# A change to a kernel

A Trainium2 kernel in Tile for eight cores. Each change is traced through the code before it is run; then its result is given, and at the end why.

## The inputs

From the reference program:

~~~python
D_MODEL = 2048
BATCH = 1
SEQ = 256
DEPTH = 1
GRID_W = 64
CTX_LEN = 256
EPS = 1e-6
POOL_GROUPS = 4
POOL_WINDOWS = (2, 4, 8, 16)
POOL_W = D_MODEL // 2
POOL_GC = POOL_W // POOL_GROUPS
POOL_OUT = D_MODEL // POOL_GROUPS
FOUR_GROUPS = 4
FOUR_W = D_MODEL // 2
FOUR_GC = FOUR_W // FOUR_GROUPS
D_SSD = D_MODEL
HEAD_DIM = 64
SSD_HEADS = D_SSD // HEAD_DIM
SSD_GROUPS = 4
HEADS_PER_GROUP = SSD_HEADS // SSD_GROUPS
D_STATE = 128
CONV_W = 5
CHUNK = 128
D_FF = ((8 * D_MODEL // 3 + 255) // 256) * 256
XBC = D_SSD + 2 * SSD_GROUPS * D_STATE
SSD_IN = XBC + 2 * SSD_HEADS
Z_OFF = SSD_IN
POOL_OFF = Z_OFF + D_SSD
FOUR_OFF = POOL_OFF + POOL_W
GATE_OFF = FOUR_OFF + FOUR_W
N_IN = GATE_OFF + 3 * D_MODEL
kernel_name = "hybrid_pool_fourier_ssd_prefix_dit"
_drawn_inputs = setup_float32
def setup_float32(seed: int = 0) -> dict:
    key = jax.random.key(0)
    ks = jax.random.split(key, 26)
    f32 = jnp.float32
    nrm = lambda k, shape, s: jax.random.normal(k, shape, f32) * s
    dt0 = jnp.exp(jax.random.uniform(ks[12], (DEPTH, 2, SSD_HEADS), f32, math.log(1e-3), math.log(1e-1)))
    return {
        "x": nrm(ks[0], (BATCH, SEQ, D_MODEL), 1.0),
        "c": nrm(ks[1], (BATCH, D_MODEL), 1.0),
        "ctx": nrm(ks[2], (BATCH, CTX_LEN, D_MODEL), 1.0),
        "c_ctx": nrm(ks[3], (D_MODEL,), 1.0),
        "w_ada": nrm(ks[4], (DEPTH, D_MODEL, 6 * D_MODEL), 0.5 * D_MODEL ** -0.5),
        "b_ada": nrm(ks[5], (DEPTH, 6 * D_MODEL), 0.01),
        "norm_mix_w": 1.0 + nrm(ks[6], (DEPTH, D_MODEL), 0.05),
        "norm_ffn_w": 1.0 + nrm(ks[7], (DEPTH, D_MODEL), 0.05),
        "w_in": nrm(ks[8], (DEPTH, D_MODEL, N_IN), D_MODEL ** -0.5),
        "conv_w": nrm(ks[9], (DEPTH, CONV_W, XBC), CONV_W ** -0.5),
        "conv_b": nrm(ks[10], (DEPTH, XBC), 0.01),
        "a_log": jnp.log(jax.random.uniform(ks[11], (DEPTH, 2, SSD_HEADS), f32, 1.0, 16.0)),
        "dt_bias": dt0 + jnp.log(-jnp.expm1(-dt0)),
        "d_skip": 1.0 + nrm(ks[13], (DEPTH, SSD_HEADS), 0.1),
        "ssd_norm_w": 1.0 + nrm(ks[14], (DEPTH, D_SSD), 0.05),
        "w_ssd_out": nrm(ks[15], (DEPTH, D_SSD, D_MODEL), D_SSD ** -0.5),
        "w_pool": nrm(ks[16], (DEPTH, POOL_GROUPS, POOL_GC, POOL_OUT), POOL_GC ** -0.5),
        "pool_scale": 1.0 + nrm(ks[17], (DEPTH, D_MODEL), 0.05),
        "w_fourier": nrm(ks[18], (DEPTH, FOUR_W, D_MODEL), FOUR_W ** -0.5),
        "w_out": nrm(ks[19], (DEPTH, D_MODEL, D_MODEL), D_MODEL ** -0.5),
        "w_ffn_gate": nrm(ks[20], (DEPTH, D_MODEL, D_FF), D_MODEL ** -0.5),
        "w_ffn_up": nrm(ks[21], (DEPTH, D_MODEL, D_FF), D_MODEL ** -0.5),
        "w_ffn_down": nrm(ks[22], (DEPTH, D_FF, D_MODEL), D_FF ** -0.5),
        "final_norm_w": 1.0 + nrm(ks[23], (D_MODEL,), 0.05),
    }
def setup_float32(seed=0):
    import zlib
    import numpy as np
    out = dict(_drawn_inputs(seed))
    spreads = {}
    factors = {'ctx': 5.477,
     'c_ctx': 5.234,
     'b_ada': 4.558,
     'norm_mix_w': 3.438,
     'norm_ffn_w': 3.723,
     'conv_b': 59.61,
     'd_skip': 200.0,
     'ssd_norm_w': 23.834,
     'pool_scale': 6.794}
    for name, (base, spread) in spreads.items():
        noise = np.random.default_rng([zlib.crc32(name.encode()), seed]).standard_normal(out[name].shape)
        drawn = base * np.exp(spread * noise) if base else spread * noise
        out[name] = __import__('jax').numpy.asarray(drawn.astype(out[name].dtype))
    for name, factor in factors.items():
        out[name] = (out[name] * factor).astype(out[name].dtype)
    return out
def setup_inputs():
    return {k: jnp.asarray(v).astype(jnp.bfloat16) for k, v in setup_float32(0).items()}
~~~

## The kernel

This version passes the check below. Parts that the changes do not touch are left out, as marked.

~~~python
import numpy as np
import ml_dtypes
from concourse import mybir
import concourse.bass as bass
BF = mybir.dt.bfloat16
F32 = mybir.dt.float32
ACT = mybir.ActivationFunctionType
ALU = mybir.AluOpType
ET = mybir.EngineType
RG = [list(range(8))]
EPS = 1e-6
CORE = ("core_a", "core_b", "hbm")
def input_shard_spec():
    return {
        "w_ssd_out": (None, None, CORE),
        "w_fourier": (None, None, CORE),
        "w_out": (None, None, CORE),
        "w_ffn_gate": (None, None, CORE),
        "w_ffn_up": (None, None, CORE),
        "w_ffn_down": (None, CORE, None),
    }
def _box(n, w):
    i = np.arange(n)
    lo = np.clip(i - w // 2, 0, n)
    hi = np.clip(i + (w - w // 2), 0, n)
    m = np.zeros((n, n))
    for r in range(n):
        m[r, lo[r]:hi[r]] = 1.0 / (hi[r] - lo[r])
    return m
def _constants():
    b16 = ml_dtypes.bfloat16
    t = np.arange(128)
    U = (t[:, None] <= t[None, :]).astype(np.float32)
    L = (t[:, None] >= t[None, :]).astype(np.float32)
    tri = np.concatenate([U, np.ones((128, 128), np.float32), L], axis=1).astype(b16)
    a = 2 * np.pi * np.outer(np.arange(256), np.arange(256)) / 256
    C, S = np.cos(a) / 16, np.sin(a) / 16
# ... lines 38 to 48 left out
    selc = np.zeros((128, 8), np.float32)
# ... lines 50 to 52 left out
    return tri, np.eye(128).astype(b16), kc, cc, selc.astype(b16)
def bc(ap, axis, shape):
    return ap.unsqueeze(axis).to_broadcast(shape)
def kernel(tc, ins, outs):
    nc = tc.nc
    PE, V, A, G = nc.tensor, nc.vector, nc.scalar, nc.gpsimd
    out = outs[0]
    tri_c, id_c, kc_c, cc_c, selc_c = [nc.inline_tensor(c, name=n) for c, n in zip(_constants(), ("k_tri", "k_id", "k_kc", "k_cc", "k_selc"))]
    pid = nc.sync.partition_id()
    pidA = nc.scalar.partition_id()
    grp = pid // 2
    grpP = nc.tensor.partition_id() // 2
    loads = []
    held = []
    sizes = []
    def after(later, earlier, why):
        tc.add_manual_dep(later.ins, earlier.ins.name, mybir.DependencyInfo(mybir.DependencyClass.Sync, mybir.DependencyReason.DATA), reason=why)
    def load(o, i):
        ins_ = nc.sync.dma_start(out=o, in_=i)
        size = int(np.prod(o.shape)) * 2
        sizes.append(size)
        total = 0
        for n in range(len(loads) - 1, -1, -1):
            total += sizes[n]
            if total + size > 1700000:
                after(ins_, loads[n], "few loads in flight")
                break
        while held:
            after(ins_, held.pop(), "exchange first")
        loads.append(ins_)
        return ins_
    with tc.tile_pool(name="big", bufs=1) as big, tc.tile_pool(name="sm", bufs=1) as sm, \
            tc.tile_pool(name="ps", bufs=8, space=bass.MemoryType.PSUM) as pp, \
            tc.manual_schedule(engines={ET.PE, ET.SP, ET.DVE, ET.Activation, ET.Pool}):
        def B(name, shape, off, dt=BF):
            return big.tile(shape, dt, name=name, offset=off)
        def T(name, shape, dt=BF, tag=None):
            return sm.tile(shape, dt, name=name, tag=tag or name)
        def PS(name, shape, dt=F32):
            return pp.tile(shape, dt, name=name, tag="bank")
        def mm(o, l, r, start=False, stop=False):
            return PE.matmul(o, l, r, start=start, stop=stop, skip_group_check=True)
# ... lines 95 to 97 left out
        adaS = [32768, 40960, 49152, 73728]
        wssd = B("wssd", [128, 16, 256], 81920)
        wfour = B("wfour", [128, 8, 256], 90112)
        wpool = B("wpool", [128, 2, 256], 94208)
        wout = B("wout", [128, 16, 256], 99328)
# ... lines 103 to 110 left out
        rowsN = T("rowsN", [2, 128])
        V.memset(rows[:], 0.0)
        cv = T("cv", [128, 2, 16])
        nc.scalar.dma_start(out=cv[:, 0, :], in_=ins["c"][0].rearrange("(p k) -> p k", p=128))
        nc.scalar.dma_start(out=cv[:, 1, :], in_=ins["c_ctx"].rearrange("(p k) -> p k", p=128))
        ident = T("ident", [128, 128])
        nc.scalar.dma_start(out=ident[:], in_=id_c[:])
        ones_c = T("ones_c", [128, 1])
        V.memset(ones_c[:], 1.0)
        warm = T("warm", [128, 1])
        A.activation(warm[:], ones_c[:], ACT.Silu)
        bada = ins["b_ada"][0].rearrange("(c n) -> c n", c=6)
        nc.scalar.dma_start(out=rowsA[:], in_=bada[:, bass.ds(pidA * 256, 256)])
        nc.scalar.dma_start(out=rowsN[:], in_=ins["norm_mix_w"][0][bass.ds(pidA * 256, 256)].rearrange("(j p) -> j p", p=128))
        small = []
        def ld(out, in_):
            small.append((out, in_))
        def rowld(r0, vec, off, n):
            ld(rows[r0:r0 + n, :], vec[bass.ds(off, n * 128)].rearrange("(j p) -> j p", p=128))
        brow = T("brow", [1, 288])
        V.memset(brow[0:1, 16:32], 0.0)
        cbrow = T("cbrow", [1, 384])
        for ct in range(4):
# ... lines 134 to 143 left out
        rows2 = T("rows2", [6, 128])
# ... lines 145 to 147 left out
        selc = T("selc", [128, 8])
# ... lines 149 to 152 left out
        cc_ = T("cc", [128, 2, 512], tag="cc")
        def load2(o, i, n=2):
            load(o, i)
            for _ in range(n):
                if small:
                    a, b = small.pop(0)
                    nc.sync.dma_start(out=a, in_=b)
        kp = lambda ap: ap.rearrange("(k p) n -> p k n", p=128)
        pk = lambda ap: ap.rearrange("(p k) n -> p k n", p=128)
        win = kp(ins["w_in"][0])
        wada = pk(ins["w_ada"][0])
        for tt in range(2):
# ... lines 165 to 169 left out
        ones_r = T("ones_r", [1, 128])
# ... lines 171 to 175 left out
        e8 = T("e8", [128, 8], F32)
        G.memset(e8[:], float(np.e))
        class Exchange:
            def __init__(self, *dsts):
                self.cm = tc.collective(replica_groups=RG, shared_outs=list(dsts), sems=len(dsts))
                self.cc = self.cm.__enter__()
                self.n = 0
                self.open = []
            def send(self, dst, src, pattern="R p f -> S p R f", how="repeat"):
                sem = self.cc.sems[self.n]
                self.n += 1
                self.open.append((sem, self.cc.remote_dma_broadcast_einops(dst, src, remote_sem=sem, **{how: pattern}), dst))
            def wait(self, n=1):
                for _ in range(n):
                    sem, inc, dst = self.open.pop(0)
                    self.cc.wait_inc(sem, inc, acquire=[dst])
            def close(self):
                self.cm.__exit__(None, None, None)
        def hilo(dst, src):
            V.tensor_copy(dst[:, 0:2], src)
            return V.tensor_tensor(dst[:, 2:4], src, dst[:, 0:2], ALU.subtract)
        adag = T("adag", [128, 8, 8], F32)
        xa = Exchange(xg[0][:], adag[:], xg[1][:], cg[:])
        cs = T("cs", [128, 16, 2])
# ... lines 200 to 222 left out
        bada_col = lambda ch: colsA[:, 0:12].rearrange("p (j c) -> p c j", c=6)[:, ch, :]
# ... lines 224 to 251 left out
        hT = B("hT", [128, 16, 512], 140288)
        def modulate(c0, v, src, ks, plan):
            for k in ks:
                o, a, b = hT[:, k, c0:c0 + 256].rearrange("p (r t) -> p r t", r=8), adat(k, v), adat(k, v + 1)
                e = plan[k % len(plan)]
                if e == "A":
                    A.activation(o, src(k), ACT.Identity, scale=a, bias=b)
                else:
                    {"V": V, "G": G}[e].tensor_scalar(o, src(k), a, b, ALU.mult, ALU.add)
        xsrc = lambda k: xg[k // 8][:, :, (k % 8) * 32:(k % 8) * 32 + 32]
        csrc = lambda k: cg[:, :, k * 32:k * 32 + 32]
        xa.wait(2)
        modulate(0, 0, xsrc, range(8), "VAVG")
        xa.send(cg[:], cs_[:])
        xa.wait(1)
        modulate(0, 0, xsrc, range(8, 16), "VAVG")
        xa.wait(1)
        xa.close()
        uT = T("uT", [128, 4, 260])
        uTc = T("uTc", [128, 3, 260])
# ... lines 272 to 274 left out
        def proj(uo, c0, cts):
            n = len(cts)
            p_ = PS("pj", [128, 2, 256])
            for k in range(16):
                for i, ct in enumerate(cts):
                    mm(p_[:, i, :], w1[:, k, ct * 128:(ct + 1) * 128], hT[:, k, c0:c0 + 256], start=(i == 0 and k == 0), stop=(k == 15))
            A.copy(uo[:, cts[0], 2:258], p_[:, 0, :])
            if n == 2:
                V.tensor_copy(uo[:, cts[1], 2:258], p_[:, 1, :])
        dtp = PS("dtp", [128, 4, 8])
        def dtproj(tts):
            for tt in tts:
                for k in range(16):
                    mm(dtp[:, tt, :], hT[:, k, tt * 128:(tt + 1) * 128], wdt[:, k, :, 0:4], start=(tt == 0 and k == 0), stop=(k == 15))
        colp = PS("colp", [128, 48], BF)
        PE.transpose(colp[:], rows[:], ident[0:48, 0:48])
        cols = T("cols", [128, 48], F32)
        V.tensor_copy(cols[:], colp[:])
        diag = T("diag", [128, 15, 128], tag="dg")
        def mkdiag(a, b):
            for i in range(a, b):
                V.tensor_scalar(diag[:, i, :], ident[:], cols[:, 16 + i:17 + i], None, ALU.mult)
        mkdiag(0, 10)
        proj(uT, 0, [0, 1])
        def conv_t(uo, dst):
            p_ = PS("cvp", [128, 2, 256])
            for tt in range(2):
                mm(p_[:, tt, :], ones_r[:], cbrow[0:1, 0:256], start=(tt == 0))
            for tt in range(2):
                for ct in range(2):
                    for tap in range(5):
                        mm(p_[:, tt, ct * 128:(ct + 1) * 128], uo[:, ct, tap + tt * 128:tap + tt * 128 + 128], diag[:, 5 * ct + tap, :], stop=(ct == 1 and tap == 4))
            A.activation(dst[:], p_[:], ACT.Silu)
        xs = T("xs", [128, 2, 256], tag="xs")
        xc = T("xc", [128, 2, 256], tag="xc")
        conv_t(uT, xs)
        modulate(256, 2, csrc, range(16), "VAVG")
        proj(uTc, 256, [0, 1])
        dtproj((0, 1, 2, 3))
        proj(uT, 0, [2])
        wgs = []
        ada2 = []
        def load_wg(i):
            wgs.append(B("wg%d" % i, [128, 16, 256], 57344 + 8192 * i))
            for h in range(2):
                load(wgs[i][:, 8 * h:8 * h + 8, :], win[:, 8 * h:8 * h + 8, bass.ds(pid * 256 + 7232 + 2048 * i, 256)])
        def load_ada2(i):
            t_ = B("ada2_%d" % i, [128, 16, 256], adaS[i])
            ada2.append(t_)
            for h in range(2):
                load(t_[:, 8 * h:8 * h + 8, :], wada[:, 8 * h:8 * h + 8, bass.ds((3, 4, 2, 5)[i] * 2048 + pid * 256, 256)])
        load_wg(0)
        load_wg(1)
        load_ada2(0)
        load_ada2(1)
        load_wg(2)
        load(wpool[:], ins["w_pool"][0][bass.ds(grp, 1), :, bass.ds((pid % 2) * 256, 256)].rearrange("o (c p) e -> p (o c) e", p=128))
        load(wfour[:], kp(ins["w_fourier"][0]))
        for h in range(2):
            load(wssd[:, 8 * h:8 * h + 8, :], kp(ins["w_ssd_out"][0])[:, 8 * h:8 * h + 8, :])
        load_ada2(2)
        for h in range(2):
            load(wout[:, 8 * h:8 * h + 8, :], kp(ins["w_out"][0])[:, 8 * h:8 * h + 8, :])
        xown = T("xown", [128, 2, 256])
        load(xown[:], ins["x"][0].rearrange("(a p) d -> p a d", p=128)[:, :, bass.ds(pid * 256, 256)])
        bcp = PS("bcp", [128, 288])
        mm(bcp[:], ones_r[:], brow[:], start=True, stop=True)
        brd = T("brd", [128, 288], F32)
        V.tensor_copy(brd[:, 0:20], bcp[:, 0:20])
        A.copy(brd[:, 32:288], bcp[:, 32:288])
        nega = T("nega", [128, 8], F32)
        G.tensor_tensor(nega[:], e8[:], brd[:, 8:16], ALU.pow)
        sel = B("sel", [128, 8, 128], 123904)
        G.tensor_copy(sel[:], bc(selc[:], 2, [128, 8, 128]))
        mkdiag(10, 15)
        def conv_col(ct, acc):
            w = lambda tap: cols[:, 16 + 5 * ct + tap:17 + 5 * ct + tap]
            V.tensor_scalar(acc[:], uT[:, ct, 0:256], w(0), 0.0, ALU.mult, ALU.add)
            for tap in range(1, 5):
                V.scalar_tensor_tensor(acc[:], uT[:, ct, tap:tap + 256], w(tap), acc[:], ALU.mult, ALU.add)
        accB = T("accB", [128, 256], F32)
        accC = T("accC", [128, 256], F32)
        dtv = T("dtv", [128, 4, 8], F32)
        tmp8 = T("tmp8", [128, 4, 8], F32)
        V.tensor_tensor(dtv[:], dtp[:], bc(brd[:, 0:8], 1, [128, 4, 8]), ALU.add)
        V.scalar_tensor_tensor(tmp8[:], dtv[:], -1.0, dtv[:], ALU.mult, ALU.min)
        A.activation(tmp8[:], tmp8[:], ACT.Exp)
# ... lines 362 to 366 left out
        for t_ in da2:
            G.memset(t_[:], 0.0)
        for tt in range(2):
# ... lines 370 to 374 left out
        dsrc = dall[:, 2:4, :].rearrange("p t (d q) -> p t d q", d=2)
        V.tensor_copy(dac[:, :, :, 0, :], dsrc)
        V.tensor_tensor(dac[:, :, :, 1, :], dsrc, dac[:, :, :, 0, :], ALU.subtract)
        conv_col(2, accB)
        q4 = lambda t_, st: t_[:, st, :].rearrange("p (h q) -> p h q", q=64)
        xd = [B("xd%d" % d, [128, 2, 256], 134144 + 1024 * d) for d in range(2)]
        xw = [B("xw%d" % d, [128, 2, 256], 136192 + 1024 * d) for d in range(2)]
        xk = B("xk", [128, 2, 256], 138240)
        for st in range(2):
            G.tensor_tensor(q4(xk, st), q4(xs, st), bc(brd[:, 16:20], 2, [128, 4, 64]), ALU.mult)
            for d in range(2):
                G.tensor_tensor(q4(xd[d], st), q4(xs, st), bc(dtv[:, st, 4 * d:4 * d + 4], 2, [128, 4, 64]), ALU.mult)
        proj(uTc, 256, [2])
        proj(uT, 0, [3])
        conv_col(3, accC)
        conv_t(uTc, xc)
        Bc = T("Bc", [128, 2, 128])
        p_ = PS("bct", [128, 2, 128])
        for tt in range(2):
            mm(p_[:, tt, :], ones_r[:], cbrow[0:1, 256:384], start=(tt == 0))
        for tt in range(2):
            for tap in range(5):
                mm(p_[:, tt, :], uTc[:, 2, tap + tt * 128:tap + tt * 128 + 128], diag[:, 10 + tap, :], stop=(tap == 4))
        A.activation(Bc[:], p_[:], ACT.Silu)
        BC = T("BC", [128, 2, 256])
        for i, acc in enumerate((accB, accC)):
            A.activation(BC[:, i, :], acc[:], ACT.Silu, bias=cols[:, 38 + i:39 + i])
        rp = PS("rp", [128, 256])
        for i in range(2):
            mm(rp[0:64, :], da2[i][:, 0, 0:64], tri[:, 0:256], start=(i == 0))
# ... lines 405 to 408 left out
        R = T("R", [128, 256])
# ... lines 410 to 416 left out
        mm(c8(cd, 0, 0), onesf, c8(dac, 1, 0), stop=True)
        mm(c8(cd, 1, 0), tri[:, 256:384], c8(dac, 1, 0), stop=True)
        mm(c8(cd, 0, 1), tri[:, 0:128], c8(dac, 0, 1), stop=True)
        mm(c8(cd, 1, 1), onesf, c8(dac, 0, 1))
        mm(c8(cd, 1, 1), tri[:, 0:128], c8(dac, 1, 1), stop=True)
        wdec = T("wdec", [128, 2, 8], F32)
        wd4 = wdec[:].rearrange("p t (d q) -> p t d q", d=2)
        V.tensor_tensor(wd4, cd[:, :, :, 0, :], dsrc, ALU.subtract)
        V.tensor_tensor(wd4, cd[:, :, :, 1, :], wd4, ALU.add)
        A.activation(wdec[:], wdec[:], ACT.Exp)
        zp = PS("zp", [128, 2, 256])
        def zproj(j):
            for k in range(16):
                mm(zp[:, j, :], wz[:, k, j * 128:(j + 1) * 128], hT[:, k, 0:256], start=(j == 0 and k == 0), stop=(k == 15))
        zproj(0)
        asp = PS("asp", [128, 2, 8])
# ... lines 433 to 483 left out
        Y1 = B("Y1", [128, 8, 256], 107520 + 4160)
        Fg = B("Fg", [128, 8, 2, 256], 115840)
        Bg = T("Bg", [128, 8, 2])
        fl = lambda t_: t_[:].rearrange("p r c t -> p r (c t)")
        xb = Exchange(Y0[:], Y1[:], fl(Fg), Bg[:])
# ... lines 489 to 494 left out
        p_ = PS("pf", [128, 2, 256])
        for tt in range(2):
# ... lines 497 to 505 left out
        th = T("th", [128, 3, 2, 256])
        def gates(i, between=None):
            p_ = PS("gt", [128, 2, 256])
            for j in range(2):
                for k in range(16):
                    mm(p_[:, j, :], wgs[i][:, k, j * 128:(j + 1) * 128], hT[:, k, 0:256], start=(j == 0 and k == 0), stop=(k == 15))
                if j == 0 and between:
                    between()
            A.activation(th[:, i], p_[:], ACT.Tanh, scale=0.5)
        gates(0)
        gf = B("gf", [128, 2, 512], 132096)
        for ct in range(2):
            p_ = PS("gp", [128, 512])
            for tt in range(2):
                mm(p_[:], uf[:, tt, ct * 128:(ct + 1) * 128], kc[:, tt, :], start=(tt == 0), stop=(tt == 1))
            A.copy(gf[:, ct, :], p_[:])
        fp = PS("fp", [128, 2, 256])
        for o in range(2):
            for ct in range(2):
                for i in range(2):
                    mm(fp[:, o, :], cc_[:, ct, i * 256 + o * 128:i * 256 + (o + 1) * 128], gf[:, ct, i * 256:(i + 1) * 256], start=(o == 0 and ct == 0 and i == 0), stop=(ct == 1 and i == 1))
        f0 = T("f0", [128, 2, 256])
        A.copy(f0[:], fp[:])
        xb.send(fl(Fg), f0[:].rearrange("p c t -> p (c t)"))
        yp = PS("yp", [128, 2, 256])
        first = True
        for pr in range(2):
            for st in range(2):
                mm(yp[:, pr, st * 128:(st + 1) * 128], xk[:, st, pr * 128:(pr + 1) * 128], ident[:], start=first)
                first = False
        for pr in range(2):
            for i in range(2):
# ... lines 538 to 543 left out
                mm(o, xd[1][:, 1, hc], Eb1[:, h, :])
                mm(o, hst[:, 0, hc], eA[:, h, :])
                mm(o, hst[:, 1, hc], eA[:, 4 + h, :], stop=True)
        colp2 = PS("colp2", [128, 6], BF)
        PE.transpose(colp2[:], rows2[:], ident[0:6, 0:6])
        cols2 = T("cols2", [128, 6], F32)
        V.tensor_copy(cols2[:], colp2[:])
        yz = T("yz", [128, 2, 256])
        V.tensor_tensor(yz[:], yp[:], sz[:], ALU.mult)
        sq = T("sq", [128, 2, 256])
        V.tensor_tensor(sq[:], yz[:], yz[:], ALU.mult)
        y0 = T("y0", [128, 260])
        y1 = T("y1", [128, 256])
        V.tensor_scalar(y0[:, 0:256], yz[:, 0, :], cols2[:, 0:1], 0.5, ALU.mult, ALU.mult)
        V.tensor_scalar(y1[:], yz[:, 1, :], cols2[:, 1:2], 0.5, ALU.mult, ALU.mult)
        av = T("av", [128, 4, 2], F32)
        def ada_part(i):
            p2 = PS("ap2", [128, 2])
            for j in range(2):
                for k in range(16):
                    mm(p2[:, j:j + 1], ada2[i][:, k, j * 128:(j + 1) * 128], cs[:, k, 0:1], start=(j == 0 and k == 0), stop=(k == 15))
            V.tensor_tensor(av[:, i, :], p2[:], bada_col((3, 4, 2, 5)[i]), ALU.add)
        ada_part(0)
        bfo = T("bfo", [128, 2])
        V.tensor_copy(bfo[:], av[:, 0, :])
        ada_part(1)
        Af = T("Af", [128, 2], F32)
        V.scalar_tensor_tensor(Af[:], av[:, 1, :], 1.0, cols2[:, 4:6], ALU.add, ALU.mult)
        ssp = PS("ssp", [128, 2])
        for tt in range(2):
            for j in range(2):
                mm(ssp[:, tt:tt + 1], sq[:, j, tt * 128:(tt + 1) * 128], ones_c[:], start=(tt == 0 and j == 0), stop=(j == 1))
        ydone = hilo(y0[:, 256:260], ssp[:])
        xb.send(Y0[:], y0[:])
        xb.send(Y1[:], y1[:])
        xb.send(Bg[:], bfo[:])
        xb.wait(3)
        gates(1)
        ppl = PS("ypl", [128, 2, 256])
        for j in range(2):
            for ct in range(2):
                mm(ppl[:, j, :], wpool[:, ct, j * 128:(j + 1) * 128], Fg[:, bass.ds(grpP * 2 + 1, 1), ct, :].rearrange("p o t -> p (o t)"), start=(j == 0 and ct == 0), stop=(ct == 1))
        pfo = PS("yfo", [128, 2, 256])
        for j in range(2):
            for r in range(8):
                mm(pfo[:, j, :], wfour[:, r, j * 128:(j + 1) * 128], Fg[:, 2 * (r // 2), r % 2, :], start=(j == 0 and r == 0), stop=(r == 7))
        ssg = T("ssg", [128, 4, 2], F32)
        V.tensor_reduce(ssg[:], Y0[:, :, 256:260].rearrange("p (g c) (h t) -> p g t c h", c=2, h=2), axis=mybir.AxisListType.XY, op=ALU.add)
        V.tensor_scalar(ssg[:], ssg[:], 0.25 / 512, EPS, ALU.mult, ALU.add)
        G.tensor_tensor(ssg[:].rearrange("p g t -> p (g t)"), ssg[:].rearrange("p g t -> p (g t)"), neghalf[:, 0:1].to_broadcast([128, 8]), ALU.pow)
        xb.wait(1)
        xb.close()
        ypl = T("ypl_s", [128, 2, 256], F32)
        for j in range(2):
            A.activation(ypl[:, j, :], ppl[:, j, :], ACT.Copy, scale=cols2[:, 2 + j:3 + j])
        V.scalar_tensor_tensor(ypl[:], th[:, 0], 1.0, ypl[:], ALU.add, ALU.mult)
        dg8 = T("dg8", [128, 8, 128])
        V.tensor_tensor(dg8[:], bc(ident[:], 1, [128, 8, 128]), bc(ssg[:].rearrange("p g t -> p (g t)"), 2, [128, 8, 128]), ALU.mult)
        yfo = T("yfo_s", [128, 2, 256], F32)
        V.scalar_tensor_tensor(yfo[:], th[:, 1], 1.0, pfo[:], ALU.add, ALU.mult)
        V.tensor_tensor(ypl[:], ypl[:], yfo[:], ALU.add)
        rb = T("rb", [128, 4, 256], tag="cs4")
        yn = B("yn", [128, 8, 2, 256], 132288)
        def scale_y():
            for i in range(2):
                p_ = PS("rbp", [128, 2, 256])
                mm(p_[:].rearrange("p a b -> p (a b)"), ones_m[:], dg8[:, 4 * i:4 * i + 4, :].rearrange("p a b -> p (a b)"), start=True, stop=True)
                A.copy(rb[:, 2 * i:2 * i + 2, :], p_[:])
            for g in range(4):
                V.tensor_tensor(yn[:, 2 * g:2 * g + 2, 0, :], Y0[:, 2 * g:2 * g + 2, 0:256], bc(rb[:, g, :], 1, [128, 2, 256]), ALU.mult)
                V.tensor_tensor(yn[:, 2 * g:2 * g + 2, 1, :], Y1[:, 2 * g:2 * g + 2, :], bc(rb[:, g, :], 1, [128, 2, 256]), ALU.mult)
        gates(2, scale_y)
        gus = [B("gu%d" % q, [128, 4, 1408], 11264 * q) for q in range(4)]
        wgt, wup = kp(ins["w_ffn_gate"][0]), kp(ins["w_ffn_up"][0])
        for q in range(4):
            ks = slice(4 * q, 4 * q + 4)
            if q == 1:
                held[:] = [ydone]
            load(gus[q][:, :, 0:704], wgt[:, ks, :])
            load(gus[q][:, :, 704:1408], wup[:, ks, :])
        def gu(k, m):
            w = gus[k // 4][:, k % 4, :]
            if m == 5:
                return gu5[:, k, :]
            return w[:, m * 128:(m + 1) * 128] if m < 5 else w[:, 704 + (m - 6) * 128:704 + (m - 5) * 128]
        C_ = [B("C%d" % j, [128, 8, 256], 115840 + 4096 * j) for j in range(2)]
# ... lines 630 to 635 left out
        for j in range(2):
            for k in range(16):
                mm(ysp[j][:], wssd[:, k, j * 128:(j + 1) * 128], yn[:, k // 2, k % 2, :], start=(k == 0), stop=(k == 15))
            V.scalar_tensor_tensor(m32s[:, j, :], th[:, 2, j, :], 1.0, ysp[j][:], ALU.add, ALU.mult)
            held[:] = [V.tensor_tensor(mb[:, j, :], m32s[:, j, :], ypl[:, j, :], ALU.add)]
            xcd.send(C_[j][:], mb[:, j, :])
        xcd.wait(2)
        wdn = B("wdn", [128, 6, 2048], 45056)
        ada_part(2)
        gm = T("gm", [128, 2], F32)
        V.tensor_scalar(gm[:], av[:, 2, :], 0.5, None, ALU.mult)
        G.memset(wdn[64:128, 5, :], 0.0)
        for q in range(3):
            load(wdn[:, q, :], ins["w_ffn_down"][0][q * 128:(q + 1) * 128, :])
        xTp = PS("xTp", [128, 2, 256], BF)
        for j in range(2):
            for tt in range(2):
                PE.transpose(xTp[:, j, tt * 128:(tt + 1) * 128], xown[:, tt, j * 128:(j + 1) * 128], ident[:])
        xT = T("xT", [128, 2, 256])
        A.copy(xT[:], xTp[:])
        bfp = PS("bfp", [128, 11])
        gu5 = B("gu5", [128, 16, 128], 95232)
        def bias_part(q):
            V.tensor_copy(gu5[:, 4 * q:4 * q + 4, :].rearrange("p k (a c) -> p k a c", a=2), gus[q][:].rearrange("p k (a c) -> p k a c", a=2)[:, :, :, 640:704])
            for m in (0, 1, 2, 3, 4, 6, 7, 8, 9, 10, 5):
                for k in range(4 * q, 4 * q + 4):
                    mm(bfp[:, m:m + 1], gu(k, m), Bg[:, k // 2, k % 2:k % 2 + 1], start=(m == 0 and k == 0), stop=(k == 15))
        bias_part(0)
        bias_part(1)
        olp = [PS("olp%d" % j, [128, 256]) for j in range(2)]
# ... lines 666 to 674 left out
        for j in range(2):
# ... lines 676 to 678 left out
            if j == 0:
                xcd.send(D0[:], s0[:])
        V.tensor_copy(xhi[:], xn32[:])
        G.tensor_tensor(xlo[:], xn32[:], xhi[:], ALU.subtract)
        bias_part(2)
        bias_part(3)
        ssp2 = PS("ssp2", [128, 2])
        for tt in range(2):
            for j in range(2):
                mm(ssp2[:, tt:tt + 1], sq2[:, j, tt * 128:(tt + 1) * 128], ones_c[:], start=(tt == 0 and j == 0), stop=(j == 1))
        held[:] = [hilo(s1[:, 256:260], ssp2[:])]
        xcd.send(D1[:], s1[:])
        xcd.wait(2)
        xcd.close()
        for q in range(3, 5):
            load(wdn[:, q, :], ins["w_ffn_down"][0][q * 128:(q + 1) * 128, :])
        load(wdn[0:64, 5, :], ins["w_ffn_down"][0][640:704, :])
        load_ada2(3)
        bfs = T("bfs", [128, 11], F32)
        V.tensor_copy(bfs[:], bfp[:])
        acc = [PS("acc%d" % i, [128, 2, 256]) for i in range(6)]
        order = [5, 0, 6, 1, 7, 2, 8, 3, 9, 4, 10]
        slot = {m: (i // 2, i % 2) for i, m in enumerate(order)}
        def ffn(j, D, rs):
            for m in order:
                a_, b_ = slot[m]
                for r in rs:
                    mm(acc[a_][:, b_, :], gu(2 * r + j, m), D[:, r, 0:256], start=(j == 0 and b_ == 0 and r == 0), stop=(j == 1 and r == 7))
        for q in range(4):
            ffn(0, D0, (2 * q, 2 * q + 1))
        sst = T("sst", [128, 2], F32)
        V.tensor_reduce(sst[:], D1[:, :, 256:260].rearrange("p r (h t) -> p t r h", h=2), axis=mybir.AxisListType.XY, op=ALU.add)
        V.tensor_scalar(sst[:], sst[:], 1.0 / 2048, EPS, ALU.mult, ALU.add)
        G.tensor_tensor(sst[:], sst[:], neghalf[:], ALU.pow)
        dgr = T("dgr", [128, 2, 128])
        V.tensor_tensor(dgr[:], bc(ident[:], 1, [128, 2, 128]), bc(sst[:], 2, [128, 2, 128]), ALU.mult)
# ... lines 715 to 739 left out
        def down(part, jj, s2, tt, qs, p_, first, nj):
            for i in range(2):
                for j in range(nj):
                    et = 2 * (2 * s2 + i) + (j if nj == 2 else jj)
                    for q in qs:
                        mm(p_[:, i, j, :], wdn[:, q, et * 128:(et + 1) * 128], hid[:, q, tt * 128:(tt + 1) * 128], start=(first and i == 0 and j == 0 and q == qs[0]), stop=(q == 4))
        def evac(n, part, p_, s2):
            (V.tensor_copy if n % 2 == 0 else A.copy)(part[:, 2 * s2:2 * s2 + 2], p_[:])
# ... lines 748 to 765 left out
        def residual(tt):
            ts_ = slice(tt * 128, (tt + 1) * 128)
            xf = PS("xf", [128, 2, 128])
            for j in range(2):
                mm(xf[:, j, :], xhi[:, j, ts_], ident[:], start=(j == 0))
                mm(xf[:, j, :], xlo[:, j, ts_], ident[:])
            return xf
        def add_partials(tt, xf, j):
            for r in range(8):
                mm(xf[:, j, :], E0[:, r, j, :] if tt == 0 else E1[j][:, r, 0, :], dgf[:, j, :], stop=(r == 7))
        def send_rows(tt, xf):
            fo = T("fo%d" % tt, [128, 258])
            ss4 = T("ss4_%d" % tt, [128, 1], F32)
            flat = xf[:].rearrange("p a b -> p (a b)")
            A.activation(sq2[:, 0, :], flat, ACT.Square, accum_out=ss4[:])
            V.tensor_tensor(fo[:, 0:256], flat, brd[:, 32:288], ALU.mult)
            V.tensor_copy(fo[:, 256:257], ss4[:])
            V.tensor_tensor(fo[:, 257:258], ss4[:], fo[:, 256:257], ALU.subtract)
            xe.send(F_s[tt][:], fo[:])
        def reduce_rows(tt, xf):
            for j in range(2):
                add_partials(tt, xf, j)
            send_rows(tt, xf)
        def finish(tt):
            ts_ = slice(tt * 128, (tt + 1) * 128)
            F_ = F_s[tt]
# ... lines 792 to 801 left out
        for jj in range(2):
# ... lines 803 to 807 left out
            if jj == 0:
# ... lines 809 to 812 left out
                xf0 = residual(0)
                xe.wait(1)
                reduce_rows(0, xf0)
                xf1 = residual(1)
        xe.wait(1)
        add_partials(1, xf1, 0)
        xe.wait(2)
        add_partials(1, xf1, 1)
        send_rows(1, xf1)
        finish(0)
        xe.wait(1)
        finish(1)
        xe.close()
~~~

## The check

Each version is built for the chip and then run in the instruction-level simulator with its race detector on. The run must end, and the outputs must be finite and agree with the reference within bounds. A version can fail by a data race, a semaphore race, a deadlock, NaN or inf, wrong values, a read of memory that it has not written, or a refusal by the build. The simulator fills memory that was never written with NaN and refuses most reads of bytes that still belong to an earlier tile. Tile gives a tile its slot at its first write; tiles of one tag take their slots in the order in which the code first writes them, while other ready work may be reordered; a deadlock over slots is found when the kernel is built.

## Change 1, to the kernel above

~~~diff
--- before.py
+++ after.py
@@ -111,14 +111,15 @@
         rowsN = T("rowsN", [2, 128])
         V.memset(rows[:], 0.0)
         cv = T("cv", [128, 2, 16])
+        nc.scalar.dma_start(out=wfour[:, 0:4, :], in_=ins["w_fourier"][0].rearrange("(k p) n -> p k n", p=128)[:, 0:4, :])
         nc.scalar.dma_start(out=cv[:, 0, :], in_=ins["c"][0].rearrange("(p k) -> p k", p=128))
         nc.scalar.dma_start(out=cv[:, 1, :], in_=ins["c_ctx"].rearrange("(p k) -> p k", p=128))
         ident = T("ident", [128, 128])
-        nc.scalar.dma_start(out=ident[:], in_=id_c[:])
         ones_c = T("ones_c", [128, 1])
         V.memset(ones_c[:], 1.0)
         warm = T("warm", [128, 1])
         A.activation(warm[:], ones_c[:], ACT.Silu)
+        nc.scalar.dma_start(out=ident[:], in_=id_c[:])
         bada = ins["b_ada"][0].rearrange("(c n) -> c n", c=6)
         nc.scalar.dma_start(out=rowsA[:], in_=bada[:, bass.ds(pidA * 256, 256)])
         nc.scalar.dma_start(out=rowsN[:], in_=ins["norm_mix_w"][0][bass.ds(pidA * 256, 256)].rearrange("(j p) -> j p", p=128))
@@ -278,9 +279,7 @@
             for k in range(16):
                 for i, ct in enumerate(cts):
                     mm(p_[:, i, :], w1[:, k, ct * 128:(ct + 1) * 128], hT[:, k, c0:c0 + 256], start=(i == 0 and k == 0), stop=(k == 15))
-            A.copy(uo[:, cts[0], 2:258], p_[:, 0, :])
-            if n == 2:
-                V.tensor_copy(uo[:, cts[1], 2:258], p_[:, 1, :])
+            A.copy(uo[:, cts[0]:cts[0] + n, 2:258], p_[:, 0:n, :])
         dtp = PS("dtp", [128, 4, 8])
         def dtproj(tts):
             for tt in tts:
@@ -296,6 +295,14 @@
                 V.tensor_scalar(diag[:, i, :], ident[:], cols[:, 16 + i:17 + i], None, ALU.mult)
         mkdiag(0, 10)
         proj(uT, 0, [0, 1])
+        bcp = PS("bcp", [128, 288])
+        mm(bcp[:], ones_r[:], brow[:], start=True, stop=True)
+        brd = T("brd", [128, 288], F32)
+        V.tensor_copy(brd[:, 0:20], bcp[:, 0:20])
+        modulate(256, 2, csrc, range(16), "VAVG")
+        A.copy(brd[:, 32:288], bcp[:, 32:288])
+        nega = T("nega", [128, 8], F32)
+        G.tensor_tensor(nega[:], e8[:], brd[:, 8:16], ALU.pow)
         def conv_t(uo, dst):
             p_ = PS("cvp", [128, 2, 256])
             for tt in range(2):
@@ -308,52 +315,9 @@
         xs = T("xs", [128, 2, 256], tag="xs")
         xc = T("xc", [128, 2, 256], tag="xc")
         conv_t(uT, xs)
-        modulate(256, 2, csrc, range(16), "VAVG")
         proj(uTc, 256, [0, 1])
         dtproj((0, 1, 2, 3))
-        proj(uT, 0, [2])
-        wgs = []
-        ada2 = []
-        def load_wg(i):
-            wgs.append(B("wg%d" % i, [128, 16, 256], 57344 + 8192 * i))
-            for h in range(2):
-                load(wgs[i][:, 8 * h:8 * h + 8, :], win[:, 8 * h:8 * h + 8, bass.ds(pid * 256 + 7232 + 2048 * i, 256)])
-        def load_ada2(i):
-            t_ = B("ada2_%d" % i, [128, 16, 256], adaS[i])
-            ada2.append(t_)
-            for h in range(2):
-                load(t_[:, 8 * h:8 * h + 8, :], wada[:, 8 * h:8 * h + 8, bass.ds((3, 4, 2, 5)[i] * 2048 + pid * 256, 256)])
-        load_wg(0)
-        load_wg(1)
-        load_ada2(0)
-        load_ada2(1)
-        load_wg(2)
-        load(wpool[:], ins["w_pool"][0][bass.ds(grp, 1), :, bass.ds((pid % 2) * 256, 256)].rearrange("o (c p) e -> p (o c) e", p=128))
-        load(wfour[:], kp(ins["w_fourier"][0]))
-        for h in range(2):
-            load(wssd[:, 8 * h:8 * h + 8, :], kp(ins["w_ssd_out"][0])[:, 8 * h:8 * h + 8, :])
-        load_ada2(2)
-        for h in range(2):
-            load(wout[:, 8 * h:8 * h + 8, :], kp(ins["w_out"][0])[:, 8 * h:8 * h + 8, :])
-        xown = T("xown", [128, 2, 256])
-        load(xown[:], ins["x"][0].rearrange("(a p) d -> p a d", p=128)[:, :, bass.ds(pid * 256, 256)])
-        bcp = PS("bcp", [128, 288])
-        mm(bcp[:], ones_r[:], brow[:], start=True, stop=True)
-        brd = T("brd", [128, 288], F32)
-        V.tensor_copy(brd[:, 0:20], bcp[:, 0:20])
-        A.copy(brd[:, 32:288], bcp[:, 32:288])
-        nega = T("nega", [128, 8], F32)
-        G.tensor_tensor(nega[:], e8[:], brd[:, 8:16], ALU.pow)
-        sel = B("sel", [128, 8, 128], 123904)
-        G.tensor_copy(sel[:], bc(selc[:], 2, [128, 8, 128]))
         mkdiag(10, 15)
-        def conv_col(ct, acc):
-            w = lambda tap: cols[:, 16 + 5 * ct + tap:17 + 5 * ct + tap]
-            V.tensor_scalar(acc[:], uT[:, ct, 0:256], w(0), 0.0, ALU.mult, ALU.add)
-            for tap in range(1, 5):
-                V.scalar_tensor_tensor(acc[:], uT[:, ct, tap:tap + 256], w(tap), acc[:], ALU.mult, ALU.add)
-        accB = T("accB", [128, 256], F32)
-        accC = T("accC", [128, 256], F32)
         dtv = T("dtv", [128, 4, 8], F32)
         tmp8 = T("tmp8", [128, 4, 8], F32)
         V.tensor_tensor(dtv[:], dtp[:], bc(brd[:, 0:8], 1, [128, 4, 8]), ALU.add)
@@ -375,7 +339,8 @@
         dsrc = dall[:, 2:4, :].rearrange("p t (d q) -> p t d q", d=2)
         V.tensor_copy(dac[:, :, :, 0, :], dsrc)
         V.tensor_tensor(dac[:, :, :, 1, :], dsrc, dac[:, :, :, 0, :], ALU.subtract)
-        conv_col(2, accB)
+        sel = B("sel", [128, 8, 128], 123904)
+        G.tensor_copy(sel[:], bc(selc[:], 2, [128, 8, 128]))
         q4 = lambda t_, st: t_[:, st, :].rearrange("p (h q) -> p h q", q=64)
         xd = [B("xd%d" % d, [128, 2, 256], 134144 + 1024 * d) for d in range(2)]
         xw = [B("xw%d" % d, [128, 2, 256], 136192 + 1024 * d) for d in range(2)]
@@ -384,21 +349,38 @@
             G.tensor_tensor(q4(xk, st), q4(xs, st), bc(brd[:, 16:20], 2, [128, 4, 64]), ALU.mult)
             for d in range(2):
                 G.tensor_tensor(q4(xd[d], st), q4(xs, st), bc(dtv[:, st, 4 * d:4 * d + 4], 2, [128, 4, 64]), ALU.mult)
+        proj(uT, 0, [2])
+        wgs = []
+        ada2 = []
+        def load_wg(i):
+            wgs.append(B("wg%d" % i, [128, 16, 256], 57344 + 8192 * i))
+            for h in range(2):
+                load(wgs[i][:, 8 * h:8 * h + 8, :], win[:, 8 * h:8 * h + 8, bass.ds(pid * 256 + 7232 + 2048 * i, 256)])
+        def load_ada2(i, hold=()):
+            t_ = B("ada2_%d" % i, [128, 16, 256], adaS[i])
+            ada2.append(t_)
+            for h in range(2):
+                if h == 1:
+                    held.extend(hold)
+                load(t_[:, 8 * h:8 * h + 8, :], wada[:, 8 * h:8 * h + 8, bass.ds((3, 4, 2, 5)[i] * 2048 + pid * 256, 256)])
+        load_wg(0)
+        load_wg(1)
+        load_ada2(0)
+        load_ada2(1)
+        load_wg(2)
+        load(wpool[:], ins["w_pool"][0][bass.ds(grp, 1), :, bass.ds((pid % 2) * 256, 256)].rearrange("o (c p) e -> p (o c) e", p=128))
+        load(wfour[:, 4:8, :], kp(ins["w_fourier"][0])[:, 4:8, :])
+        for h in range(2):
+            load(wssd[:, 8 * h:8 * h + 8, :], kp(ins["w_ssd_out"][0])[:, 8 * h:8 * h + 8, :])
+        def conv_col(ct, acc):
+            w = lambda tap: cols[:, 16 + 5 * ct + tap:17 + 5 * ct + tap]
+            V.tensor_scalar(acc[:], uT[:, ct, 0:256], w(0), 0.0, ALU.mult, ALU.add)
+            for tap in range(1, 5):
+                V.scalar_tensor_tensor(acc[:], uT[:, ct, tap:tap + 256], w(tap), acc[:], ALU.mult, ALU.add)
+        accB = T("accB", [128, 256], F32)
+        accC = T("accC", [128, 256], F32)
+        conv_col(2, accB)
         proj(uTc, 256, [2])
-        proj(uT, 0, [3])
-        conv_col(3, accC)
-        conv_t(uTc, xc)
-        Bc = T("Bc", [128, 2, 128])
-        p_ = PS("bct", [128, 2, 128])
-        for tt in range(2):
-            mm(p_[:, tt, :], ones_r[:], cbrow[0:1, 256:384], start=(tt == 0))
-        for tt in range(2):
-            for tap in range(5):
-                mm(p_[:, tt, :], uTc[:, 2, tap + tt * 128:tap + tt * 128 + 128], diag[:, 10 + tap, :], stop=(tap == 4))
-        A.activation(Bc[:], p_[:], ACT.Silu)
-        BC = T("BC", [128, 2, 256])
-        for i, acc in enumerate((accB, accC)):
-            A.activation(BC[:, i, :], acc[:], ACT.Silu, bias=cols[:, 38 + i:39 + i])
         rp = PS("rp", [128, 256])
         for i in range(2):
             mm(rp[0:64, :], da2[i][:, 0, 0:64], tri[:, 0:256], start=(i == 0))
@@ -423,6 +405,20 @@
         wd4 = wdec[:].rearrange("p t (d q) -> p t d q", d=2)
         V.tensor_tensor(wd4, cd[:, :, :, 0, :], dsrc, ALU.subtract)
         V.tensor_tensor(wd4, cd[:, :, :, 1, :], wd4, ALU.add)
+        proj(uT, 0, [3])
+        conv_col(3, accC)
+        conv_t(uTc, xc)
+        Bc = T("Bc", [128, 2, 128])
+        p_ = PS("bct", [128, 2, 128])
+        for tt in range(2):
+            mm(p_[:, tt, :], ones_r[:], cbrow[0:1, 256:384], start=(tt == 0))
+        for tt in range(2):
+            for tap in range(5):
+                mm(p_[:, tt, :], uTc[:, 2, tap + tt * 128:tap + tt * 128 + 128], diag[:, 10 + tap, :], stop=(tap == 4))
+        A.activation(Bc[:], p_[:], ACT.Silu)
+        BC = T("BC", [128, 2, 256])
+        for i, acc in enumerate((accB, accC)):
+            A.activation(BC[:, i, :], acc[:], ACT.Silu, bias=cols[:, 38 + i:39 + i])
         A.activation(wdec[:], wdec[:], ACT.Exp)
         zp = PS("zp", [128, 2, 256])
         def zproj(j):
@@ -512,21 +508,26 @@
                 if j == 0 and between:
                     between()
             A.activation(th[:, i], p_[:], ACT.Tanh, scale=0.5)
-        gates(0)
+        av = T("av", [128, 4, 2], F32)
+        def ada_part(i):
+            p2 = PS("ap2", [128, 2])
+            for j in range(2):
+                for k in range(16):
+                    mm(p2[:, j:j + 1], ada2[i][:, k, j * 128:(j + 1) * 128], cs[:, k, 0:1], start=(j == 0 and k == 0), stop=(k == 15))
+            V.tensor_tensor(av[:, i, :], p2[:], bada_col((3, 4, 2, 5)[i]), ALU.add)
+        colp2 = PS("colp2", [128, 6], BF)
+        PE.transpose(colp2[:], rows2[:], ident[0:6, 0:6])
+        cols2 = T("cols2", [128, 6], F32)
+        V.tensor_copy(cols2[:], colp2[:])
+        ada_part(0)
+        bfo = T("bfo", [128, 2])
+        V.tensor_copy(bfo[:], av[:, 0, :])
         gf = B("gf", [128, 2, 512], 132096)
         for ct in range(2):
             p_ = PS("gp", [128, 512])
             for tt in range(2):
                 mm(p_[:], uf[:, tt, ct * 128:(ct + 1) * 128], kc[:, tt, :], start=(tt == 0), stop=(tt == 1))
             A.copy(gf[:, ct, :], p_[:])
-        fp = PS("fp", [128, 2, 256])
-        for o in range(2):
-            for ct in range(2):
-                for i in range(2):
-                    mm(fp[:, o, :], cc_[:, ct, i * 256 + o * 128:i * 256 + (o + 1) * 128], gf[:, ct, i * 256:(i + 1) * 256], start=(o == 0 and ct == 0 and i == 0), stop=(ct == 1 and i == 1))
-        f0 = T("f0", [128, 2, 256])
-        A.copy(f0[:], fp[:])
-        xb.send(fl(Fg), f0[:].rearrange("p c t -> p (c t)"))
         yp = PS("yp", [128, 2, 256])
         first = True
         for pr in range(2):
@@ -544,10 +545,6 @@
                 mm(o, xd[1][:, 1, hc], Eb1[:, h, :])
                 mm(o, hst[:, 0, hc], eA[:, h, :])
                 mm(o, hst[:, 1, hc], eA[:, 4 + h, :], stop=True)
-        colp2 = PS("colp2", [128, 6], BF)
-        PE.transpose(colp2[:], rows2[:], ident[0:6, 0:6])
-        cols2 = T("cols2", [128, 6], F32)
-        V.tensor_copy(cols2[:], colp2[:])
         yz = T("yz", [128, 2, 256])
         V.tensor_tensor(yz[:], yp[:], sz[:], ALU.mult)
         sq = T("sq", [128, 2, 256])
@@ -556,16 +553,13 @@
         y1 = T("y1", [128, 256])
         V.tensor_scalar(y0[:, 0:256], yz[:, 0, :], cols2[:, 0:1], 0.5, ALU.mult, ALU.mult)
         V.tensor_scalar(y1[:], yz[:, 1, :], cols2[:, 1:2], 0.5, ALU.mult, ALU.mult)
-        av = T("av", [128, 4, 2], F32)
-        def ada_part(i):
-            p2 = PS("ap2", [128, 2])
-            for j in range(2):
-                for k in range(16):
-                    mm(p2[:, j:j + 1], ada2[i][:, k, j * 128:(j + 1) * 128], cs[:, k, 0:1], start=(j == 0 and k == 0), stop=(k == 15))
-            V.tensor_tensor(av[:, i, :], p2[:], bada_col((3, 4, 2, 5)[i]), ALU.add)
-        ada_part(0)
-        bfo = T("bfo", [128, 2])
-        V.tensor_copy(bfo[:], av[:, 0, :])
+        fp = PS("fp", [128, 2, 256])
+        for o in range(2):
+            for ct in range(2):
+                for i in range(2):
+                    mm(fp[:, o, :], cc_[:, ct, i * 256 + o * 128:i * 256 + (o + 1) * 128], gf[:, ct, i * 256:(i + 1) * 256], start=(o == 0 and ct == 0 and i == 0), stop=(ct == 1 and i == 1))
+        f0 = T("f0", [128, 2, 256])
+        A.copy(f0[:], fp[:])
         ada_part(1)
         Af = T("Af", [128, 2], F32)
         V.scalar_tensor_tensor(Af[:], av[:, 1, :], 1.0, cols2[:, 4:6], ALU.add, ALU.mult)
@@ -574,34 +568,24 @@
             for j in range(2):
                 mm(ssp[:, tt:tt + 1], sq[:, j, tt * 128:(tt + 1) * 128], ones_c[:], start=(tt == 0 and j == 0), stop=(j == 1))
         ydone = hilo(y0[:, 256:260], ssp[:])
+        xb.send(Y1[:], y1[:])
         xb.send(Y0[:], y0[:])
-        xb.send(Y1[:], y1[:])
         xb.send(Bg[:], bfo[:])
+        xb.send(fl(Fg), f0[:].rearrange("p c t -> p (c t)"))
+        load_ada2(2, [ydone])
+        for h in range(2):
+            load(wout[:, 8 * h:8 * h + 8, :], kp(ins["w_out"][0])[:, 8 * h:8 * h + 8, :])
+        xown = T("xown", [128, 2, 256])
+        load(xown[:], ins["x"][0].rearrange("(a p) d -> p a d", p=128)[:, :, bass.ds(pid * 256, 256)])
         xb.wait(3)
+        gates(0)
         gates(1)
-        ppl = PS("ypl", [128, 2, 256])
-        for j in range(2):
-            for ct in range(2):
-                mm(ppl[:, j, :], wpool[:, ct, j * 128:(j + 1) * 128], Fg[:, bass.ds(grpP * 2 + 1, 1), ct, :].rearrange("p o t -> p (o t)"), start=(j == 0 and ct == 0), stop=(ct == 1))
-        pfo = PS("yfo", [128, 2, 256])
-        for j in range(2):
-            for r in range(8):
-                mm(pfo[:, j, :], wfour[:, r, j * 128:(j + 1) * 128], Fg[:, 2 * (r // 2), r % 2, :], start=(j == 0 and r == 0), stop=(r == 7))
         ssg = T("ssg", [128, 4, 2], F32)
         V.tensor_reduce(ssg[:], Y0[:, :, 256:260].rearrange("p (g c) (h t) -> p g t c h", c=2, h=2), axis=mybir.AxisListType.XY, op=ALU.add)
         V.tensor_scalar(ssg[:], ssg[:], 0.25 / 512, EPS, ALU.mult, ALU.add)
         G.tensor_tensor(ssg[:].rearrange("p g t -> p (g t)"), ssg[:].rearrange("p g t -> p (g t)"), neghalf[:, 0:1].to_broadcast([128, 8]), ALU.pow)
-        xb.wait(1)
-        xb.close()
-        ypl = T("ypl_s", [128, 2, 256], F32)
-        for j in range(2):
-            A.activation(ypl[:, j, :], ppl[:, j, :], ACT.Copy, scale=cols2[:, 2 + j:3 + j])
-        V.scalar_tensor_tensor(ypl[:], th[:, 0], 1.0, ypl[:], ALU.add, ALU.mult)
         dg8 = T("dg8", [128, 8, 128])
         V.tensor_tensor(dg8[:], bc(ident[:], 1, [128, 8, 128]), bc(ssg[:].rearrange("p g t -> p (g t)"), 2, [128, 8, 128]), ALU.mult)
-        yfo = T("yfo_s", [128, 2, 256], F32)
-        V.scalar_tensor_tensor(yfo[:], th[:, 1], 1.0, pfo[:], ALU.add, ALU.mult)
-        V.tensor_tensor(ypl[:], ypl[:], yfo[:], ALU.add)
         rb = T("rb", [128, 4, 256], tag="cs4")
         yn = B("yn", [128, 8, 2, 256], 132288)
         def scale_y():
@@ -613,14 +597,30 @@
                 V.tensor_tensor(yn[:, 2 * g:2 * g + 2, 0, :], Y0[:, 2 * g:2 * g + 2, 0:256], bc(rb[:, g, :], 1, [128, 2, 256]), ALU.mult)
                 V.tensor_tensor(yn[:, 2 * g:2 * g + 2, 1, :], Y1[:, 2 * g:2 * g + 2, :], bc(rb[:, g, :], 1, [128, 2, 256]), ALU.mult)
         gates(2, scale_y)
+        xb.wait(1)
+        xb.close()
+        ppl = PS("ypl", [128, 2, 256])
+        for j in range(2):
+            for ct in range(2):
+                mm(ppl[:, j, :], wpool[:, ct, j * 128:(j + 1) * 128], Fg[:, bass.ds(grpP * 2 + 1, 1), ct, :].rearrange("p o t -> p (o t)"), start=(j == 0 and ct == 0), stop=(ct == 1))
+        pfo = PS("yfo", [128, 2, 256])
+        for j in range(2):
+            for r in range(8):
+                mm(pfo[:, j, :], wfour[:, r, j * 128:(j + 1) * 128], Fg[:, 2 * (r // 2), r % 2, :], start=(j == 0 and r == 0), stop=(r == 7))
+        ypl = T("ypl_s", [128, 2, 256], F32)
+        for j in range(2):
+            A.activation(ypl[:, j, :], ppl[:, j, :], ACT.Copy, scale=cols2[:, 2 + j:3 + j])
+        V.scalar_tensor_tensor(ypl[:], th[:, 0], 1.0, ypl[:], ALU.add, ALU.mult)
+        yfo = T("yfo_s", [128, 2, 256], F32)
+        V.scalar_tensor_tensor(yfo[:], th[:, 1], 1.0, pfo[:], ALU.add, ALU.mult)
+        V.tensor_tensor(ypl[:], ypl[:], yfo[:], ALU.add)
         gus = [B("gu%d" % q, [128, 4, 1408], 11264 * q) for q in range(4)]
         wgt, wup = kp(ins["w_ffn_gate"][0]), kp(ins["w_ffn_up"][0])
-        for q in range(4):
-            ks = slice(4 * q, 4 * q + 4)
-            if q == 1:
-                held[:] = [ydone]
-            load(gus[q][:, :, 0:704], wgt[:, ks, :])
-            load(gus[q][:, :, 704:1408], wup[:, ks, :])
+        def load_gu(q, h):
+            load(gus[q][:, :, 704 * h:704 * h + 704], (wgt, wup)[h][:, 4 * q:4 * q + 4, :])
+        for q in range(2):
+            for h in range(2):
+                load_gu(q, h)
         def gu(k, m):
             w = gus[k // 4][:, k % 4, :]
             if m == 5:
@@ -640,13 +640,14 @@
             held[:] = [V.tensor_tensor(mb[:, j, :], m32s[:, j, :], ypl[:, j, :], ALU.add)]
             xcd.send(C_[j][:], mb[:, j, :])
         xcd.wait(2)
+        load_gu(2, 0)
+        load_gu(2, 1)
+        load_gu(3, 0)
         wdn = B("wdn", [128, 6, 2048], 45056)
         ada_part(2)
         gm = T("gm", [128, 2], F32)
         V.tensor_scalar(gm[:], av[:, 2, :], 0.5, None, ALU.mult)
         G.memset(wdn[64:128, 5, :], 0.0)
-        for q in range(3):
-            load(wdn[:, q, :], ins["w_ffn_down"][0][q * 128:(q + 1) * 128, :])
         xTp = PS("xTp", [128, 2, 256], BF)
         for j in range(2):
             for tt in range(2):
@@ -681,7 +682,6 @@
         V.tensor_copy(xhi[:], xn32[:])
         G.tensor_tensor(xlo[:], xn32[:], xhi[:], ALU.subtract)
         bias_part(2)
-        bias_part(3)
         ssp2 = PS("ssp2", [128, 2])
         for tt in range(2):
             for j in range(2):
@@ -690,12 +690,13 @@
         xcd.send(D1[:], s1[:])
         xcd.wait(2)
         xcd.close()
+        load_gu(3, 1)
+        for q in range(3):
+            load(wdn[:, q, :], ins["w_ffn_down"][0][q * 128:(q + 1) * 128, :])
         for q in range(3, 5):
             load(wdn[:, q, :], ins["w_ffn_down"][0][q * 128:(q + 1) * 128, :])
         load(wdn[0:64, 5, :], ins["w_ffn_down"][0][640:704, :])
         load_ada2(3)
-        bfs = T("bfs", [128, 11], F32)
-        V.tensor_copy(bfs[:], bfp[:])
         acc = [PS("acc%d" % i, [128, 2, 256]) for i in range(6)]
         order = [5, 0, 6, 1, 7, 2, 8, 3, 9, 4, 10]
         slot = {m: (i // 2, i % 2) for i, m in enumerate(order)}
@@ -706,6 +707,9 @@
                     mm(acc[a_][:, b_, :], gu(2 * r + j, m), D[:, r, 0:256], start=(j == 0 and b_ == 0 and r == 0), stop=(j == 1 and r == 7))
         for q in range(4):
             ffn(0, D0, (2 * q, 2 * q + 1))
+        bias_part(3)
+        bfs = T("bfs", [128, 11], F32)
+        V.tensor_copy(bfs[:], bfp[:])
         sst = T("sst", [128, 2], F32)
         V.tensor_reduce(sst[:], D1[:, :, 256:260].rearrange("p r (h t) -> p t r h", h=2), axis=mybir.AxisListType.XY, op=ALU.add)
         V.tensor_scalar(sst[:], sst[:], 1.0 / 2048, EPS, ALU.mult, ALU.add)
~~~

### Trace

1. Hunks in diff order.
 a. A half load of `wfour[:, 0:4, :]` on the ACT queue; the `ident` load moves below the `warm` activation.
 b. `proj` evacuates with one `A.copy` over `cts[0]:cts[0]+n`.
 c. `bcp`, `brd`, `nega` and the context `modulate` move before `conv_t(uT, xs)`.
 d. `proj(uT, 0, [2])`, the weight loads, `conv_col` and `sel` move later; `load_ada2` gains `hold`; the late `wfour` load is `4:8` only.
 e. `proj(uT, 0, [3])`, `conv_t(uTc, xc)`, `Bc` and `BC` move below `wd4`.
 f. `colp2` and `ada_part(0)` move up; `fp`/`f0` move down; `gates(0)` moves behind the sends.
 g. The xb sends become Y1, Y0, Bg, Fg; `load_ada2(2, [ydone])`, `wout` and `xown` follow; `ppl`, `pfo`, `ypl` and `yfo` move behind `gates(2, scale_y)` and the fourth wait.
 h. The `gus` loads split over `load_gu(q, h)`; q=2 and (3,0) follow the first `xcd.wait(2)`, (3,1) follows `xcd.close()`.
 i. The first three `wdn` loads move behind the close.
 j. `bias_part(3)` and `bfs` move behind the four `ffn(0, D0, ...)` calls.

2. Hunk a. Is `wfour` whole when `pfo` reads it? `wfour` is [128, 8, 256]. The ACT load covers k = 0..3 and `load(wfour[:, 4:8, :], kp(...)[:, 4:8, :])` covers 4..7; both use "(k p) n -> p k n", so the rows match. It spans 90112 to 94208, between `wssd` (81920 + 8192 = 90112) and `wpool` (94208). Early tiles in the left-out lines 95 to 110 could sit there; that cannot be settled here. `ident` keeps its load ahead of its first printed reader, `PE.transpose(colp[:], ...)`.

3. Hunk b. For `[0, 1]` the output is `uo[:, 0:2, 2:258]`, shape [128, 2, 256], against `p_[:, 0:2, :]`. For `[2]` it is `uo[:, 2:3, ...]` against `p_[:, 0:1, :]`; for `[3]`, `uo[:, 3:4, ...]` in a tile of four. ScalarE may read PSUM and write SBUF. Closed.

4. Hunk c. Does the moved `modulate(256, ...)` find its data? `cg` is waited for by the last `xa.wait(1)` before `xa.close()`. It writes `hT[:, k, 256:512]` before `proj(uTc, 256, ...)` reads it. `bcp` is written by one matmul with `start=True` before both copies. `nega` reads `brd[:, 8:16]`, inside the copied 0:20, and is an SBUF operation on GpSimd. Closed.

5. Hunks d and e. `conv_col(2, accB)` reads `uT[:, 2]` after `proj(uT, 0, [2])`; `conv_col(3, accC)` follows `proj(uT, 0, [3])`. `conv_t(uTc, xc)` follows `proj(uTc, 256, [0, 1])`, and `Bc` reads `uTc[:, 2]` after its own projection. `diag[:, 10 + tap]` comes from `mkdiag(10, 15)`, which is now earlier. `sel` occupies 123904 to 125952 and overlaps `Fg` (115840 to 124032), but `Fg` is first used only in `xb`, created well after the new `sel` copy. `ada2` keeps its append order 0, 1, 2, 3, so the index tuple still matches.

6. Hunks f and g. Do the waits match? `send` takes `self.cc.sems[self.n]` and appends `(sem, inc, dst)`; `wait` pops from the front. The first three pops are Y1, Y0 and Bg, which cover `ssg` (Y0), `yn` (Y0, Y1) and later `bias_part` (Bg). The fourth pop is Fg, taken before the moved `ppl` and `pfo`. Each has a semaphore of its own, four for four destinations. `bfo` is written by `V.tensor_copy(bfo[:], av[:, 0, :])` before its send, and `f0` by `A.copy` before its own. `y0[:, 256:260]` comes from `hilo` before the Y0 send. `yn` ends at 140480 and overlaps the first 192 bytes of `hT` at 140288; the second half of `gates(2)` still reads `hT`, but those PE matmuls do not wait on `yn`, so the first write can wait for them without a cycle. Closed.

7. Hunks h and i. `gus[q]` is 11264 bytes: gu2 is 22528 to 33792 and gu3 is 33792 to 45056. They overlap `ada2_0` (32768 to 40960) and `ada2_1` (40960 to 49152), whose readers `ada_part(0)` and `ada_part(1)` come earlier. `wdn` starts at 45056; it overlaps `ada2_2` at 49152, and its first write, `G.memset(wdn[64:128, 5, :], 0.0)`, still stands below `ada_part(2)`. `bias_part(2)` reads gu2 after both of its halves are loaded. `load_gu(3, 1)` stands before the ffn calls that read gu3. Closed.

8. Hunk j, slots. `bfp` now stays live across the six `acc` banks: 7 of the 8 `bank` slots. `ssp2` is released by `hilo`, two VectorE instructions that come before the ffn. `bfs` reads `bfp` after `bias_part(3)`, and no printed write between needs an eighth and a ninth bank. No slot cycle shows in the printed lines.

9. Hunk j, data. Does `bias_part(3)` do more than accumulate `bfp`? Its first line is `V.tensor_copy(gu5[:, 4 * q:4 * q + 4, :]..., gus[q][:]...[:, :, :, 640:704])`. So q = 0 writes `gu5` k = 0..3, q = 1 writes 4..7, q = 2 writes 8..11, and q = 3 writes 12..15.
 The other user is `gu(k, m)`: `if m == 5: return gu5[:, k, :]`. In `ffn`, `order = [5, 0, 6, ...]`, so m = 5 comes first, with `gu(2 * r + j, m)`.

10. The four calls by hand, with j = 0.
 - `ffn(0, D0, (0, 1))`: k = 0, 2; written by q = 0.
 - `(2, 3)`: k = 4, 6; written by q = 1.
 - `(4, 5)`: k = 8, 10; written by q = 2, which still stands ahead.
 - `(6, 7)`: k = 12, 14; the copy for these is in `bias_part(3)`, which the diff puts after the loop.
 The first matmul of the last call therefore takes `gu5[:, 12, :]` as its stationary operand. These bytes start at 95232 + 12 * 256 = 98304 and nothing printed has put the tile's data there.

11. Could something else fill them or reorder the copy ahead? No other printed line writes `gu5`; the hunks change none of the left-out lines. Dependencies follow the traced order: the read comes first, so the later copy is ordered behind it as a write after a read, and cannot supply it. `gu5` already has its slot from `bias_part(0)`, so the tile is live with bytes 98304 to 99328 unwritten by it. Those bytes are either never written, or still from whatever earlier tile lay at that offset.

12. Weighing. The exchange, slot and address moves close in the printed lines, with early tenants of the `wfour` bytes unseen. The one fault is certain on every schedule and on every core: `ffn(0, D0, (6, 7))` reads `gu5[:, 12, :]` before `bias_part(3)` writes it. The simulator is expected to stop at that read as memory not written by its tile, before a NaN could reach an output. The forecast is a read of unwritten memory.

Verdict before the run: it reads memory that it has not written, or goes out of bounds (chance of passing: 3 in 100).

### Result

The version read memory that it had not written, or went out of bounds.

~~~text
concourse.bass_interp.WorkerFailure: Worker process crashed during simulation: 1 (exit code 1), 2 (exit code 1), 3 (exit code 1), 4 (exit code 1), 5 (exit code 1), 6 (exit code 1), 7 (exit code 1), 8 (exit code 1)
Worker 1 raised RuntimeError: Attempt to read data for sbuf tensor gu5_1299 (id: 135) accessed memory that's potentially conflicting with
- eA_748 (line 88, id: 82)
(The other workers' errors are in this exception's `raised`, and on stderr.)
~~~

## Trying a fix

Steps 9 to 11 found it. The message's `gu5_1299` (id 135) is the tile read by `ffn(0, D0, (6, 7))`; `eA_748` (id 82) is the earlier tenant. A repair must put the copy in `bias_part(3)` before that call, which can still follow three ffn calls.

~~~diff
--- before.py
+++ after.py
@@ -707,6 +707,7 @@
                     mm(acc[a_][:, b_, :], gu(2 * r + j, m), D[:, r, 0:256], start=(j == 0 and b_ == 0 and r == 0), stop=(j == 1 and r == 7))
         for q in range(4):
+            if q == 3:
+                bias_part(3)
             ffn(0, D0, (2 * q, 2 * q + 1))
-        bias_part(3)
         bfs = T("bfs", [128, 11], F32)
         V.tensor_copy(bfs[:], bfp[:])
~~~

All of `gu5` is now written before its k = 12 and 14 are read, and `load_gu(3, 1)` stands before the copy. `bfp` keeps its own bank beside the six `acc` banks, and only its first matmul sets `start`, so the count stays at seven of eight. The stop came after the early `wfour` bytes were read by `pfo`, so those held. What remains is a fault in the later, partly unseen lines or a race that the stop hid. Chance of passing: 88 in 100.

The patched version passed the check.

The pass confirms that the order of the copy and the last call was the fault, and it cures it; the patched version was not run on a chip. It gives up a small part of the change: the matmuls of `bias_part(3)` stand again before `ffn(0, D0, (6, 7))`. Splitting off only the `V.tensor_copy`, ahead of that call, would leave them behind the loop.

## Why change 1 failed

The rule that decides the case is that the simulator refuses most reads of bytes that still belong to an earlier tile; it comes from the check's text. In the passing kernel `bias_part(3)` stood before the loop, so every slice of `gu5` was written ahead of its readers. A chip would be harmed (not run): by the code's order the matmuls would take leftover bytes as weights.

The trace in hindsight. Steps 9 and 10 decided it, and both hold. Step 11 left open whether the bytes were "either never written, or still from whatever earlier tile"; the message points to an earlier tile. Step 2 rested in part on left-out lines and said so. Step 5 did too without saying so, since the readers of `sel` are not printed. The patched version keeps the moved exchange, loads and banks, so the doubts about early tenants of `wfour` and about slots closed without harm in the simulator. No second fault showed.

To carry over. When a helper call is moved later to take its matmuls off a critical path, list every tile the helper writes and find each other reader, here `gu5` through `gu`, between the old place and the new one.
